# A change to a kernel

A Trainium2 kernel in Tile for eight cores. Each change is traced through the code before it is run; then its result is given, and at the end why.

## The inputs

From the reference program:

~~~python
D_MODEL = 1024
BATCH = 1
SEQ = 256
DEPTH = 2
GRID_W = 64
CTX_LEN = 256
NA_HEADS = 8
NA_HEAD_DIM = 64
NA_WIDTH = NA_HEADS * NA_HEAD_DIM
NA_KR_MAX = 8
NA_KC = 16
SC_WIDTH = D_MODEL - NA_WIDTH
SC_CONV_W = 3
IN_WIDTH = 3 * NA_WIDTH + 3 * SC_WIDTH
CONF_CONV_W = 31
N_EXPERTS = 16
N_GROUPS = 4
EXPERTS_PER_GROUP = N_EXPERTS // N_GROUPS
TOP_K = 2
EXPERT_FF = 512
N_EVEN = (DEPTH + 1) // 2
N_ODD = DEPTH // 2
EPS = 1e-6
kernel_name = "hybrid_natten_shortconv_conformer_grouped_moe_dit"
SPLITS = [NA_WIDTH, 2 * NA_WIDTH, 3 * NA_WIDTH, 3 * NA_WIDTH + SC_WIDTH, 3 * NA_WIDTH + 2 * SC_WIDTH]
_drawn_inputs = setup_float32
def setup_float32(seed: int = 0) -> dict:
    key = jax.random.key(0)
    ks = iter(jax.random.split(key, 32))
    nrm = lambda shape, s: jax.random.normal(next(ks), shape, jnp.float32) * s
    d = D_MODEL
    return {
        "x": nrm((BATCH, SEQ, d), 1.0),
        "c": nrm((BATCH, d), 1.0),
        "ctx": nrm((BATCH, CTX_LEN, d), 1.0),
        "c_ctx": nrm((d,), 1.0),
        "norm1_g": 1.0 + nrm((DEPTH, d), 0.02),
        "norm2_g": 1.0 + nrm((DEPTH, d), 0.02),
        "w_mod": nrm((DEPTH, d, 6 * d), 0.5 * d ** -0.5),
        "b_mod": nrm((DEPTH, 6 * d), 0.02),
        "na_w_in": nrm((N_EVEN, d, IN_WIDTH), d ** -0.5),
        "na_rpb": nrm((N_EVEN, NA_HEADS, 2 * NA_KR_MAX - 1, 2 * NA_KC - 1), 0.02),
        "sc_conv_w": nrm((N_EVEN, SC_CONV_W, SC_WIDTH), SC_CONV_W ** -0.5),
        "ab_w_out": nrm((N_EVEN, d, d), d ** -0.5),
        "cf_pw1_w": nrm((N_ODD, d, 2 * d), d ** -0.5),
        "cf_pw1_b": nrm((N_ODD, 2 * d), 0.02),
        "cf_dw_w": nrm((N_ODD, CONF_CONV_W, d), CONF_CONV_W ** -0.5),
        "cf_dw_b": nrm((N_ODD, d), 0.02),
        "cf_ln_g": 1.0 + nrm((N_ODD, d), 0.02),
        "cf_ln_b": nrm((N_ODD, d), 0.02),
        "cf_pw2_w": nrm((N_ODD, d, d), d ** -0.5),
        "cf_pw2_b": nrm((N_ODD, d), 0.02),
        "router_w": nrm((d, N_EXPERTS), d ** -0.5),
        "router_b": nrm((N_EXPERTS,), 0.01),
        "moe_w1": nrm((DEPTH, N_EXPERTS, d, EXPERT_FF), d ** -0.5),
        "moe_w3": nrm((DEPTH, N_EXPERTS, d, EXPERT_FF), d ** -0.5),
        "moe_w2": nrm((DEPTH, N_EXPERTS, EXPERT_FF, d), EXPERT_FF ** -0.5),
        "final_g": 1.0 + nrm((d,), 0.02),
    }
def setup_float32(seed=0):
    import zlib
    import numpy as np
    out = dict(_drawn_inputs(seed))
    spreads = {}
    factors = {'na_rpb': 64.0,
     'cf_pw1_b': 5.407,
     'cf_ln_g': 16.992,
     'cf_ln_b': 7.218,
     'cf_pw2_b': 13.894,
     'final_g': 8.093}
    for name, (base, spread) in spreads.items():
        noise = np.random.default_rng([zlib.crc32(name.encode()), seed]).standard_normal(out[name].shape)
        drawn = base * np.exp(spread * noise) if base else spread * noise
        out[name] = __import__('jax').numpy.asarray(drawn.astype(out[name].dtype))
    for name, factor in factors.items():
        out[name] = (out[name] * factor).astype(out[name].dtype)
    return out
def setup_inputs():
    return {k: jnp.asarray(v).astype(jnp.bfloat16) for k, v in setup_float32(0).items()}
~~~

## The kernel

This version passes the check below. Parts that the changes do not touch are left out, as marked.

~~~python
import numpy as np
import ml_dtypes
import concourse.bass as bass
from concourse import mybir
from concourse.expressions import smax, smin
BF = mybir.dt.bfloat16
F32 = mybir.dt.float32
I32 = mybir.dt.int32
ALU = mybir.AluOpType
AF = mybir.ActivationFunctionType
AX = mybir.AxisListType
RG = [list(range(8))]
EPS = 1e-6
D = 1024
CAP = 128
def input_shard_spec():
    a = ("core_a", "core_b", "hbm")
    return {
        "na_rpb": (None, a, None, None),
        "sc_conv_w": (None, None, a),
        "ab_w_out": (None, None, a),
        "cf_dw_w": (None, None, a),
        "cf_dw_b": (None, a),
        "cf_pw2_w": (None, None, a),
        "cf_pw2_b": (None, a),
    }
def host_consts():
    ident = np.eye(128, dtype=np.float32)
# ... lines 29 to 38 left out
    v01 = np.tile(valid, (2, 4))
    vneg = (v01 - 1.0) * 30000.0
    upper = upper + 1024.0 * ident
    iota = np.tile(np.arange(128, dtype=np.float32), (128, 1))
    bf = np.concatenate([ident, flip, upper, ones, v01, vneg, iota], axis=1)
    return bf.astype(ml_dtypes.bfloat16)
def kernel(tc, ins, outs):
    nc = tc.nc
    V, S, G, T, SP = nc.vector, nc.scalar, nc.gpsimd, nc.tensor, nc.sync
    pid = nc.partition_id()
    cbf_d = nc.inline_tensor(host_consts(), name="kconst_bf")
    with tc.sbuf_pool(name="sb", bufs=1) as p, tc.psum_pool(name="pa", bufs=4) as pa, \
            tc.psum_pool(name="pb", bufs=2) as pb, tc.psum_pool(name="pss", bufs=2) as pss:
        def bank(pool, tag, dt=F32):
            return pool.tile([128, 512 if dt == F32 else 1024], dt, name=tag + ("f" if dt == F32 else "h"), tag=tag)
        def A4(dt=F32):
            return bank(pa, "a", dt)
        def B2(dt=F32):
            return bank(pb, "b", dt)
        def SM(dt=F32):
            return bank(pss, "s", dt)
        shared = {"abR": "R1", "pay4R": "R1", "pay8R": "R1", "sq": "sq", "sq4": "sq", "sq5": "sq", "sq8": "sq",
                  "pay5R": "payR", "tg": "PT", "gcs": "rbc", "us": "sgm", "early_a": "w1_1", "early_b": "w3_1", "early_c": "w2_1"}
        def sb(shape, dt, name):
            base = name[2:] if name[:2] in ("M0", "M1", "O0", "O1") and name[2:] != "x1" else name
            return p.tile(shape, dt, name=name, tag=shared.get(base, base))
        def wait_for(dma, inst):
            tc.add_manual_dep(dma.ins, inst.ins.name, mybir.DependencyInfo(mybir.DependencyClass.Sync, mybir.DependencyReason.DATA), reason="load window")
# ... lines 67 to 81 left out
        S.dma_start(out=kb[:, 0:128], in_=cbf_d[:, 0:128])
        S.dma_start(out=ct[0:8, :], in_=ins["c"].rearrange("a (k d) -> (a k) d", d=128))
        S.dma_start(out=ct[8:16, :], in_=ins["c_ctx"].rearrange("(k d) -> k d", d=128))
        SP.dma_start(out=xin[:, 0:2, :], in_=ins["x"][0].rearrange("(i p) d -> p i d", p=128))
        SP.dma_start(out=wmA, in_=ins["w_mod"][0].rearrange("(k p) n -> p k n", p=128)[:, :, bass.ds(pid * 256, 256)])
        SP.dma_start(out=xin[:, 2:4, :], in_=ins["ctx"][0].rearrange("(i p) d -> p i d", p=128))
        pr1 = sb([128, 128], BF, "pr1")
        S.dma_start(out=pr1[0:16, :], in_=ins["norm1_g"].rearrange("l (k d) -> (l k) d", d=128))
        S.dma_start(out=pr1[16:32, :], in_=ins["norm2_g"].rearrange("l (k d) -> (l k) d", d=128))
        S.dma_start(out=pr1[32:128, :], in_=ins["b_mod"].rearrange("l (k d) -> (l k) d", d=128))
# ... lines 92 to 98 left out
        small = [(pr3[60:63, 64:128], ins["sc_conv_w"][0]), (pr3[28:44, 0:64], dw[0:31:2, 0:64]), (pr3[28:43, 64:128], dw[1:31:2, 0:64]),
                 (pr3[44:59, 0:64], dw[1:31:2, 64:128]), (pr3[44:60, 64:128], dw[0:31:2, 64:128]),
                 (pr3[0:8, :], ins["cf_ln_g"].rearrange("a (k d) -> (a k) d", d=128)), (pr3[8:16, :], ins["cf_ln_b"].rearrange("a (k d) -> (a k) d", d=128)),
                 (pr3[16:24, :], ins["final_g"].rearrange("(k d) -> k d", d=128)), (pr3[24:25, :], ins["cf_pw1_b"][0:1, bass.ds(pid * 128, 128)]),
                 (pr3[25:26, :], ins["cf_pw1_b"][0:1, bass.ds(pid * 128 + 1024, 128)]), (pr3[26:27, :], ins["cf_dw_b"][0:1, :]), (pr3[27:28, :], ins["cf_pw2_b"][0:1, :])]
        small += [(rwo[:], ins["router_w"][bass.ds(pid * 128, 128), :]), (rbr[:], ins["router_b"].rearrange("(a e) -> a e", a=1))]
        for o, i_ in small[0:6]:
            G.dma_start(out=o, in_=i_)
# ... lines 107 to 116 left out
        def load_projections(gate):
            for s in (0, 1, 2, 4, 5, 3):
                d = SP.dma_start(out=win[:, :, s, :], in_=ins["na_w_in"][0].rearrange("(k p) n -> p k n", p=128)[:, :, bass.ds(s * 512 + pid * 64, 64)])
                wait_for(d, gate)
            SP.dma_start(out=kb[:, 128:1152], in_=cbf_d[:, 128:1152])
            rp = ins["na_rpb"][0, 0, 0, 0:1]
            for t in range(2):
                for rr in range(2):
                    r = 2 * t + rr
                    ap = bass.AP(tensor=rp.tensor, offset=(7 - r) * 31 - 48, ap=[[1, 64], [31, 4], [1, 64]])
                    SP.dma_start(out=braw[rr * 64:rr * 64 + 64, t, :].rearrange("p (a b) -> p a b", a=4), in_=ap)
            wmb = ins["w_mod"][0].rearrange("(k p) n -> p k n", p=128)
            big = [(wmB[:, h * 4:h * 4 + 4], wmb[:, h * 4:h * 4 + 4, bass.ds(pid * 512 + 2048, 512)]) for h in range(2)]
            big += [(wout[0:64], ins["ab_w_out"][0][0:512].rearrange("(k p) n -> p k n", p=64)), (wout[64:128], ins["ab_w_out"][0][512:1024].rearrange("(k p) n -> p k n", p=64))]
            for o, i_ in big:
                SP.dma_start(out=o, in_=i_)
            SP.dma_start(out=rw[:], in_=ins["router_w"].rearrange("(k p) e -> p k e", p=128))
        moe_w = {}
        def weight(nm, l):
            if (nm, l) not in moe_w:
                moe_w[nm, l] = sb([128, 2, 4, 1024] if nm == "w2" else [128, 2, 8, 512], BF, f"{nm}_{l}")
            return moe_w[nm, l]
        wmC = sb([128, 8, 768], BF, "wmC")
        pw1 = sb([128, 8, 256], BF, "pw1")
        pw2 = sb([128, 8, 128], BF, "pw2")
        def ex(name, l, e):
            t = ins[name][l]
            return t[bass.ds(pid + 8 * e, 1)].rearrange("a r n -> (a r) n").rearrange("(k p) n -> p k n", p=128)
        def up_chunk(l, e, hf, j):
            sn = ("w1", "w3")[j]
            nm = "moe_" + sn
            return lambda: SP.dma_start(out=weight(sn, l)[:, e, :, hf * 256:hf * 256 + 256], in_=ex(nm, l, e)[:, :, hf * 256:hf * 256 + 256])
        def dn_chunk(l, e, n):
            return lambda: SP.dma_start(out=weight("w2", l)[:, e, :, n * 512:n * 512 + 512], in_=ex("moe_w2", l, e)[:, :, n * 512:n * 512 + 512])
        def moe_chunks(l):
            return [up_chunk(l, e, hf, j) for e in range(2) for hf in range(2) for j in range(2)] + [dn_chunk(l, e, n) for e in range(2) for n in range(2)]
        wm1 = ins["w_mod"][1].rearrange("(k p) n -> p k n", p=128)
        pwv = ins["cf_pw1_w"][0].rearrange("(k p) n -> p k n", p=128)
        c_mod1 = lambda: SP.dma_start(out=wmC[:, :, 0:256], in_=wm1[:, :, bass.ds(pid * 256, 256)])
        c_mod2 = [(lambda h: lambda: SP.dma_start(out=wmC[:, h * 4:h * 4 + 4, 256:768], in_=wm1[:, h * 4:h * 4 + 4, bass.ds(pid * 512 + 2048, 512)]))(h) for h in range(2)]
        c_pw1 = [(lambda h: lambda: SP.dma_start(out=pw1[:, :, h * 128:h * 128 + 128], in_=pwv[:, :, bass.ds(pid * 128 + h * 1024, 128)]))(h) for h in (1, 0)]
        c_pw2 = lambda: SP.dma_start(out=pw2[:], in_=ins["cf_pw2_w"][0].rearrange("(k p) n -> p k n", p=128))
        m0, m1c = moe_chunks(0), moe_chunks(1)
        plan = [m0[0:2], m0[2:4], m0[4:12] + [c_mod1] + c_pw1, c_mod2[:1], c_mod2[1:] + [c_pw2] + m1c[0:3], m1c[3:5], m1c[5:7], m1c[7:], []]
        def window(i, inst):
            for f in plan[i]:
                d = f()
                if inst is not None:
                    wait_for(d, inst)
        ident = kb[:, 0:128]
        flip = kb[:, 128:256]
        upper = kb[:, 256:384]
        onesb = kb[:, 384:512]
        v01 = kb[:, 512:768]
        vneg = kb[:, 768:1024]
        iota = iota2 = kb[:, 1024:1152]
        kf = sb([128, 128], F32, "kf")
        V.tensor_copy(kf[:], ident)
        identf = kf[:]
        id2 = sb([128, 64], BF, "id2")
        V.tensor_tensor(id2[:], ident[:, 0:64], ident[:, 64:128], op=ALU.add)
        epst = sb([128, 1], F32, "epst")
        V.memset(epst[:], EPS)
        def exchange(pairs, pattern, mode, stream=None):
            with tc.collective(replica_groups=RG, shared_outs=[d for d, _ in pairs], sems=len(pairs), stream=stream) as cc:
                incs = [cc.remote_dma_broadcast_einops(d, s_, remote_sem=sem, **{mode: pattern}) for (d, s_), sem in zip(pairs, cc.sems)]
                for (d, _), sem, inc in zip(pairs, cc.sems, incs):
                    cc.wait_inc(sem, inc, acquire=[d])
        def allgather(*pairs, stream=None):
            exchange(pairs, "R p f -> S p R f", "repeat", stream)
        def alltoall(*pairs):
            exchange(pairs, "R p S f -> S p R f", "rearrange")
        gates, hooks = {}, {}
        def follow(inst, prev):
            tc.add_manual_dep(inst.ins, prev.ins.name, mybir.DependencyInfo(mybir.DependencyClass.NoSync, mybir.DependencyReason.SCHED_ONLY), reason="issue order")
            return inst
        def table(name, after):
            follow(S.preload_act_table_set(name), after)
        LNEXP, SILU = "natural_log_exp_and_others", "silu_and_others"
        def rstd_of(ss, n, name, scale=1.0 / D):
            ln = sb([128, n], F32, name + "_ln")
            S.activation(ln[:], ss, AF.Ln, bias=epst[:], scale=scale)
            rs = sb([128, n], F32, name + "_rs")
            hooks["exp"] = S.activation(rs[:], ln[:], AF.Exp, scale=-0.5)
            return rs
        def warm(n, prev, dst, cols=512):
            for _ in range(n):
                m = T.matmul(dst[:, 0:cols], zer[:, 0:128], zer[:, 0:cols], start=True, stop=True)
                if prev is not None:
                    follow(m, prev)
            return m
        wt = A4()
        warm(7, None, wt)
        ctp = SM(BF)
        ctt = T.transpose(ctp[:, 0:16], ct[:], ident[0:16, 0:16])
        cte = sb([128, 16], F32, "cte")
        hooks["cte"] = S.activation(cte[:], ctp[:, 0:16], AF.Exp, scale=-1.0)
        V.tensor_scalar(cte[:], cte[:], 1e30, 1.0, op0=ALU.min, op1=ALU.add)
        V.reciprocal(cte[:], cte[:])
        sT = sb([128, 8, 2], BF, "sT")
        hooks["sT"] = V.tensor_tensor(sT[:].rearrange("p k v -> p v k"), ctp[:, 0:16].rearrange("p (v k) -> p v k", v=2), cte[:].rearrange("p (v k) -> p v k", v=2), op=ALU.mult)
        def modmm(w, nb, v, name, c0=0, stream=None, prev=None, prevc=None):
            ps = SM()
            for b in range(nb):
                for k in range(8):
                    mm = T.matmul(ps[:, b * v:b * v + v], w[:, k, c0 + b * 128:c0 + b * 128 + 128], sT[:, k, 0:v], start=(k == 0), stop=(k == 7))
                    if prev is not None:
                        follow(mm, prev)
            hooks["gemv"] = mm
            loc = sb([128, nb * v], F32, name + "_l")
            gates[name] = V.tensor_copy(loc[:], ps[:, 0:nb * v])
            if prevc is not None:
                follow(gates[name], prevc)
            al = sb([128, 8, nb * v], F32, name + "_a")
            allgather((al[:], loc[:]), stream=stream)
# ... lines 232 to 237 left out
        window(0, None)
        qkx, qkc = B2(), B2()
        prp = SM(BF)
        lprp = follow(T.transpose(prp[:, 0:128], pr1[:], ident), warm(3, hooks["gemv"], qkx))
        prm = sb([128, 128], F32, "prm")
        prmc = S.copy(prm[:], prp[:, 0:128])
        def g1n(l):
            return prm[:, l * 8:l * 8 + 8]
        def g2n(l):
            return prm[:, 16 + l * 8:24 + l * 8]
        def bm(l, c):
            return prm[:, 32 + l * 48 + c * 8:40 + l * 48 + c * 8]
        ssx = sb([128, 4], F32, "ssx")
        def square(i, prev):
            if i % 2 == 0:
                q = S.activation(xn[:, i, :], xin[:, i, :], AF.Square, accum_out=ssx[:, i:i + 1])
            else:
                q = V.scalar_tensor_tensor(xn[:, i, :], xin[:, i, :], 1.0, xin[:, i, :], op0=ALU.mult, op1=ALU.mult, accum_out=ssx[:, i:i + 1])
            return follow(q, prev)
        def normx(i, prev):
            return follow(V.tensor_scalar(xn[:, i, :], xin[:, i, :], rsx[i // 2][:, i % 2:i % 2 + 1], None, op0=ALU.mult), prev)
# ... lines 259 to 276 left out
        def pe(inst):
            nonlocal ordered
            if ordered is not None:
                follow(inst, ordered)
            ordered = inst
            return inst
# ... lines 283 to 321 left out
        follow(V.tensor_tensor(bmask, braw, v01.unsqueeze(1).to_broadcast([128, 2, 256]), op=ALU.mult), kx)
        V.tensor_tensor(bmask, bmask, vneg.unsqueeze(1).to_broadcast([128, 2, 256]), op=ALU.add)
# ... lines 324 to 355 left out
        PT = sb([128, 4, 256], BF, "PT")
        def normalise(t):
            V.reciprocal(rsums[t][:], rsums[t][:])
            V.tensor_scalar(prob[:, t], prob[:, t], rsums[t][:], None, op0=ALU.mult)
            pt = A4(BF)
            for kt in range(4):
                last = T.transpose(pt[:, kt * 128:kt * 128 + 128], prob[:, t, kt * 128:kt * 128 + 128], ident)
            return pt, last
# ... lines 364 to 387 left out
        def biased(m, l, c, name):
            t = sb([128, 8], F32, name)
            V.tensor_tensor(t[:], m, bm(l, c), op=ALU.add)
            return t
        def own(t, name, prev=None):
            o = sb([128, 1], F32, name)
            c = V.tensor_copy(o[:], t[:, bass.ds(pid, 1)])
            if prev is not None:
                follow(c, prev)
            return o
        def scaled(m, l, c, g, name):
            t = biased(m, l, c, name)
            V.scalar_tensor_tensor(t[:], t[:], 1.0, g, op0=ALU.add, op1=ALU.mult)
            return t
# ... lines 402 to 410 left out
        def layer_consts(l, m, prev=None):
            n = f"L{l}"
            d = dict()
            def seq(inst):
                if d.get("last") is not None:
                    follow(inst, d["last"])
                d["last"] = inst
            d["last"] = prev
            def bias(c, nm):
                t = sb([128, 8], F32, nm)
                seq(V.tensor_tensor(t[:], m[:, (c - 2) * 8:(c - 2) * 8 + 8], bm(l, c), op=ALU.add))
                return t
            def pick(t, nm):
                o = sb([128, 1], F32, nm)
                seq(V.tensor_copy(o[:], t[:, bass.ds(pid, 1)]))
                return o
# ... lines 427 to 433 left out
            seq(V.tensor_scalar(d["arw"][:], rwf[:], d["A2o"][:], None, op0=ALU.mult))
            d["g2o"] = pick(g2, n + "g2o")
            shh = sb([128, 8], BF, n + "shh")
            seq(V.tensor_copy(shh[:], d["sh2"][:]))
            def token_bias(prev_pe, prev_v):
                cp = SM()
                for k in range(8):
                    mm = T.matmul(cp[:, 0:16], shh[:, k:k + 1].to_broadcast([128, 128]), rw[:, k, :], start=(k == 0), stop=(k == 7))
                    if prev_pe is not None:
                        follow(mm, prev_pe)
                ctok = sb([128, 16], F32, n + "ctok")
                c = V.tensor_copy(ctok[:], cp[:, 0:16])
                if prev_v is not None:
                    follow(c, prev_v)
                d["ctok"], d["gate"] = ctok, c
            d["token_bias"] = token_bias
            return d
        dj = sb([128, 32, 64], BF, "dj")
        def diagonals(a, b, prev):
            for j in range(a, b):
                follow(V.tensor_scalar(dj[:, j, :], id2[:], pm3[:, 28 + j:29 + j], None, op0=ALU.mult), prev)
        def out_stage(l, yps, res, d, win_i):
            n = f"O{l}"
            x1 = sb([128, 256], F32, n + "x1")
            xa = sb([128, 256], BF, n + "xa")
            sq = sb([128, 256], BF, n + "sq")
            for t in range(2):
                c = slice(t * 128, t * 128 + 128)
                V.scalar_tensor_tensor(x1[:, c], yps[t], d["g1o"][:], res[:, c], op0=ALU.mult, op1=ALU.add)
                S.activation(sq[:, c], x1[:, c], AF.Square)
                V.tensor_scalar(xa[:, c], x1[:, c], d["A2o"][:], None, op0=ALU.mult)
# ... lines 465 to 471 left out
            for i in range(2):
                ltr = T.transpose(tp[:, i * 128:i * 128 + 128], xa[:, i * 128:i * 128 + 128], ident)
            d["token_bias"](ltr, stc)
            d["ltr"] = ltr
            pay = sb([128, 256], BF, n + "pay")
            rdy = S.copy(pay[:], tp[:, 0:256])
            stR = sb([128, 8, 34], F32, n + "stR")
            payR = sb([128, 8, 256], BF, n + "payR")
            allgather((stR[:], st[:]), (payR[:], pay[:]))
            window(win_i, d["gate"])
            return x1, payR, stR
        def moe(l, payR, stR, d, res, win_i, mid=None):
            n = f"M{l}"
            first = A4()
            warm(16 if l == 0 else 24, d["ltr"], first)
            red = sb([128, 2, 17], F32, n + "red")
            V.reduce_sum(red[:].rearrange("p a b -> p (a b)"), stR[:].rearrange("p r f -> p f r"), axis=AX.X)
            rs = rstd_of(red[:, :, 16], 2, n + "rs")
            lg = sb([128, 2, 16], F32, n + "lg")
            for i in range(2):
                V.scalar_tensor_tensor(lg[:, i], red[:, i, 0:16], rs[:, i:i + 1], d["ctok"][:], op0=ALU.mult, op1=ALU.add)
            sc = sb([128, 2, 16], F32, n + "sc")
            table(SILU, S.activation(sc[:], lg[:], AF.Exp, scale=-1.0))
            V.tensor_scalar(sc[:], sc[:], 1e30, 1.0, op0=ALU.min, op1=ALU.add)
            V.reciprocal(sc[:], sc[:])
            sel = sb([128, 2, 16], F32, n + "sel")
            V.tensor_tensor(sel[:], sc[:], rb[:].unsqueeze(1).to_broadcast([128, 2, 16]), op=ALU.add)
            P = sb([128, 2, 4, 4, 4], F32, n + "P")
            for i in range(2):
                V.tensor_tensor(P[:, i], sc[:, i].rearrange("p (g e) -> p g e", g=4).unsqueeze(2).to_broadcast([128, 4, 4, 4]), rbx[:], op=ALU.add)
            V.tensor_tensor(P[:].rearrange("p i g a b -> p (i g a) b"), P[:].rearrange("p i g a b -> p (i g a) b"),
                            sel[:].rearrange("p i e -> p (i e)").unsqueeze(2).to_broadcast([128, 32, 4]), op=ALU.add)
            rm = sb([128, 2, 16], F32, n + "rm")
            V.reduce_max(rm[:].rearrange("p i e -> p (i e)"), P[:].rearrange("p i g a b -> p (i g a) b"), axis=AX.X)
            gm = sb([128, 2], F32, n + "gm")
            V.reduce_max(gm[:], rm[:], axis=AX.X)
            mask = sb([128, 2, 16], F32, n + "mask")
            V.tensor_tensor(mask[:], rm[:], gm[:].unsqueeze(2).to_broadcast([128, 2, 16]), op=ALU.is_ge)
            mko = sb([128, 2, 2], BF, n + "mko")
            V.tensor_copy(mko[:].unsqueeze(3), mask[:].rearrange("p i (h r) -> p i h r", h=2)[:, :, :, bass.ds(pid, 1)])
            mkb = sb([128, 2, 16], BF, n + "mkb")
            V.tensor_copy(mkb[:], mask[:])
            pp = SM()
            T.matmul(pp[:, 0:2], upper, mko[:, 0, :], start=True, stop=True)
            T.matmul(pp[:, 2:4], upper, mko[:, 1, :], start=True, stop=False)
            T.matmul(pp[:, 2:4], onesb, mko[:, 0, :], start=False, stop=True)
            T.matmul(pp[:, 4:6], onesb, mko[:, 0, :], start=True, stop=False)
            lpp = T.matmul(pp[:, 4:6], onesb, mko[:, 1, :], start=False, stop=True)
            cp = SM()
            for i in range(2):
                lcp = follow(T.matmul(cp[:, 0:16], onesb, mkb[:, i], start=(i == 0), stop=(i == 1)), lpp)
            warm(3, lcp, first)
            ci = sb([1, 2], I32, n + "ci")
            pos = sb([128, 2, 2], F32, n + "pos")
            V.tensor_scalar(pos[:].rearrange("p i e -> p (i e)"), pp[:, 0:4], -1024.0, None, op0=ALU.add)
            sg = sb([128, 2, 2, 128], BF, n + "sg")
            for e in range(2):
                for i in range(2):
                    lsg = V.tensor_scalar(sg[:, i, e], iota, pos[:, i, e:e + 1], rs[:, i:i + 1], op0=ALU.is_equal, op1=ALU.mult)
            V.tensor_scalar(ci[:], pp[0:1, 4:6], 16.0, 128.0, op0=ALU.max, op1=ALU.min)
            top = sb([1, 1], I32, n + "top")
            follow(V.reduce_max(top[:], cp[0:1, 0:16], axis=AX.X), lsg)
            hg = sb([128, 2, 8, 128], BF, n + "hg")
            shape = [T.shape_register(2 * l + e) for e in range(2)]
            act = sb([128, 2, 4, 128], BF, n + "act")
            yc = sb([128, 2, 1024], BF, n + "yc")
            def gather(e):
                for kk in range(2):
                    ps = first if e + kk == 0 else A4()
                    for k4 in range(4):
                        for i in range(2):
                            lastg = T.matmul(ps[:, k4 * 128:k4 * 128 + 128], payR[:, kk * 4 + k4, i * 128:i * 128 + 128], sg[:, i, e], start=(i == 0), stop=(i == 1))
                    if kk == 0:
                        hooks["hg"] = V.tensor_tensor(hg[:, e, 0:4], ps[:].rearrange("p (a b) -> p a b", a=4), d["sh2"][:, 0:4].unsqueeze(2).to_broadcast([128, 4, 128]), op=ALU.add)
                    else:
                        for k4 in range(4):
                            k = 4 + k4
                            S.activation(hg[:, e, k], ps[:, k4 * 128:k4 * 128 + 128], AF.Identity, bias=d["sh2"][:, k:k + 1])
                return lastg
            def up(e, hf):
                ps = A4()
                for f in range(2):
                    for (w, o) in ((weight("w1", l), 0), (weight("w3", l), 256)):
                        for k in range(8):
                            fo = (hf * 2 + f) * 128
                            o_, m_ = ps[:, o + f * 128:o + f * 128 + 128], hg[:, e, k]
                            if k > 0:
                                o_, m_ = o_.shape_from_register(shape[e]), m_.shape_from_register(shape[e])
                            mm = T.matmul(o_, w[:, e, k, fo:fo + 128], m_, start=(k == 0), stop=(k == 7))
                            follow(mm, ms)
                si = sb([128, 256], F32, n + f"si{hf}")
                last = S.activation(si[:], ps[:, 0:256], AF.Silu)
                prod = V.tensor_tensor(act[:, e, hf * 2:hf * 2 + 2].rearrange("p a b -> p (a b)"), si[:], ps[:, 256:512], op=ALU.mult)
                hooks["prod"] = prod
                return last
            lastg = gather(0)
            if l == 0:
                diagonals(0, 12, hooks["hg"])
            cnt = [T.value_load(ci[0:1, e:e + 1], min_val=16, max_val=128) for e in range(2)]
            ms = T.move_shape(shape, [[(1, c)] for c in cnt])
            follow(ms, lastg)
            up(0, 0)
            gather(1)
            hg1 = hooks["hg"]
            up(0, 1)
            up(1, 0)
            last = up(1, 1)
            table(LNEXP, last)
            if l == 0:
                diagonals(12, 20, hooks["prod"])
            ws = sb([128, 2, 16], F32, n + "ws")
            V.tensor_tensor(ws[:], mask[:], sc[:], op=ALU.mult)
            wsum = sb([128, 2], F32, n + "wsum")
            V.reduce_sum(wsum[:], ws[:], axis=AX.X)
            V.reciprocal(wsum[:], wsum[:])
            gt = sb([128, 2, 2], F32, n + "gt")
            V.tensor_tensor(gt[:].unsqueeze(3), ws[:].rearrange("p i (h r) -> p i h r", h=2)[:, :, :, bass.ds(pid, 1)],
                            wsum[:].unsqueeze(2).unsqueeze(3).to_broadcast([128, 2, 2, 1]), op=ALU.mult)
            gs = sb([128, 2, 2, 128], BF, n + "gs")
            gtp = B2(BF)
            for i in range(2):
                for e in range(2):
                    g_ = V.tensor_scalar(gs[:, i, e], iota, pos[:, i, e:e + 1], gt[:, i, e:e + 1], op0=ALU.is_equal, op1=ALU.mult)
                    follow(g_, hg1)
                    T.transpose(gtp[:, e * 256 + i * 128:e * 256 + i * 128 + 128], gs[:, i, e], ident)
            gT = sb([128, 2, 256], BF, n + "gT")
            V.tensor_copy(gT[:].rearrange("p e t -> p (e t)"), gtp[:, 0:512])
            for e in range(2):
                for nn in range(2):
                    ps = A4()
                    for f in range(4):
                        lastd = T.matmul(ps[:], act[:, e, f], weight("w2", l)[:, e, f, nn * 512:nn * 512 + 512], start=(f == 0), stop=(f == 3))
                    if e == 1 and nn == 1:
                        S.copy(yc[:, e, 512:800], ps[:, 0:288])
                        V.tensor_copy(yc[:, e, 800:1024], ps[:, 288:512])
                    elif nn == 0:
                        S.copy(yc[:, e, 0:512], ps[:])
                    else:
                        ycv = V.tensor_copy(yc[:, e, 512:1024], ps[:])
                        if l == 0:
                            diagonals(20, 32, ycv)
                if e == 1 and mid is not None:
                    mid(lastd)
            def second_pass(sums):
                V.tensor_scalar(pos[:], pos[:], -float(CAP), None, op0=ALU.add)
                tp2 = A4(BF)
                for i in range(2):
                    for e in range(2):
                        V.tensor_scalar(sg[:, i, e], iota2, pos[:, i, e:e + 1], rs[:, i:i + 1], op0=ALU.is_equal, op1=ALU.mult)
                        V.tensor_scalar(gs[:, i, e], iota2, pos[:, i, e:e + 1], gt[:, i, e:e + 1], op0=ALU.is_equal, op1=ALU.mult)
                        T.transpose(tp2[:, e * 256 + i * 128:e * 256 + i * 128 + 128], gs[:, i, e], ident)
                V.tensor_copy(gT[:].rearrange("p e t -> p (e t)"), tp2[:, 0:512])
                for kk in range(4):
                    pg = A4()
                    for k2 in range(2):
                        for i in range(2):
                            T.matmul(pg[:, k2 * 256:k2 * 256 + 256], payR[:, kk * 2 + k2, i * 128:i * 128 + 128], sg[:, i].rearrange("p e s -> p (e s)"), start=(i == 0), stop=(i == 1))
                    for k2 in range(2):
                        k = kk * 2 + k2
                        V.tensor_scalar(hg[:, :, k], pg[:, k2 * 256:k2 * 256 + 256].rearrange("p (e s) -> p e s", e=2), d["sh2"][:, k:k + 1], None, op0=ALU.add)
                for e in range(2):
                    p1, p3 = A4(), A4()
                    for k in range(8):
                        T.matmul(p1[:], hg[:, e, k], weight("w1", l)[:, e, k], start=(k == 0), stop=(k == 7))
                    for k in range(8):
                        T.matmul(p3[:], hg[:, e, k], weight("w3", l)[:, e, k], start=(k == 0), stop=(k == 7))
                    for hf in range(2):
                        c = slice(hf * 256, hf * 256 + 256)
                        si = sb([128, 256], F32, n + f"si{hf}")
                        lsi = S.activation(si[:], p1[:, c], AF.Silu)
                        V.tensor_tensor(yc[:, e, c], si[:], p3[:, c], op=ALU.mult)
                    pt = A4(BF)
                    for f in range(4):
                        T.transpose(pt[:, f * 128:f * 128 + 128], yc[:, e, f * 128:f * 128 + 128], ident)
                    V.tensor_copy(act[:, e].rearrange("p f s -> p (f s)"), pt[:, 0:512])
                    for nn in range(2):
                        pd = A4()
                        for f in range(4):
                            T.matmul(pd[:], act[:, e, f], weight("w2", l)[:, e, f, nn * 512:nn * 512 + 512], start=(f == 0), stop=(f == 3))
                        V.tensor_copy(yc[:, e, nn * 512:nn * 512 + 512], pd[:])
                table(LNEXP, lsi)
                for kk in range(4):
                    pd = A4()
                    for k2 in range(2):
                        k = kk * 2 + k2
                        for e in range(2):
                            T.matmul(pd[:, k2 * 256:k2 * 256 + 256], yc[:, e, k * 128:k * 128 + 128], gT[:, e], start=(e == 0), stop=(e == 1))
                    for t in range(2):
                        V.tensor_copy(a2i[t][:, kk * 2:kk * 2 + 2], pd[:].rearrange("p (k t c) -> p k t c", k=2, t=2)[:, :, t])
                alltoall((hg[:, 0], a2i[0][:]), (hg[:, 1], a2i[1][:]))
                for r in range(8):
                    T.matmul(sums, ident, hg[:, :, r], start=(r == 0), stop=(r == 7))
                V.scalar_tensor_tensor(res[:], sums, d["g2o"][:], res[:], op0=ALU.mult, op1=ALU.add)
            a2i = [sb([128, 8, 128], BF, n + f"a2i{t}") for t in range(2)]
            a2o = [sb([128, 8, 128], BF, n + f"a2o{t}") for t in range(2)]
            for t in range(2):
                for kk in range(2):
                    ps = A4()
                    for k4 in range(4):
                        k = kk * 4 + k4
                        for e in range(2):
                            lsc = T.matmul(ps[:, k4 * 128:k4 * 128 + 128], yc[:, e, k * 128:k * 128 + 128], gT[:, e, t * 128:t * 128 + 128], start=(e == 0), stop=(e == 1))
                    o = a2i[t][:, kk * 4:kk * 4 + 4].rearrange("p a b -> p (a b)")
                    S.copy(o[:, 0:288], ps[:, 0:288])
                    rdy = V.tensor_copy(o[:, 288:512], ps[:, 288:512])
            alltoall((a2o[0][:], a2i[0][:]), (a2o[1][:], a2i[1][:]))
            window(win_i, rdy)
            sums = [B2(), B2()]
            warm(3, lsc, sums[0])
            most = nc.values_load(top[0:1, 0:1], min_val=0, max_val=256)
            with tc.If(most > CAP, preferred_fallthrough_block=False):
                second_pass(sums[0][:, 128:384])
            for t in range(2):
                for r in range(8):
                    T.matmul(sums[t][:, 0:128], ident, a2o[t][:, r, :], start=(r == 0), stop=(r == 7))
            return [sums[t][:, 0:128] for t in range(2)]
        def chan_sum(dst, src):
            for i in range(2):
                m = T.matmul(dst[:, i:i + 1], src[:, i * 128:i * 128 + 128], onesb[:, 0:1], start=True, stop=True)
            return m
        lay0 = layer_consts(0, modB[:].rearrange("p r b -> p (r b)"), p2)
        yps = [B2(), B2()]
        for t in range(2):
            for k in range(8):
                T.matmul(yps[t][:, 0:128], wout[:, k, :], abR[:, t, k, :], start=(k == 0), stop=(k == 7))
        x1, payR, stR = out_stage(0, [y[:, 0:128] for y in yps], xres[:], lay0, 2)
        c1 = {}
        def early_mod(prev):
            m = modmm(wmC, 2, 1, "modC1", stream="mod", prev=prev)
            m = m[:].rearrange("p r b -> p (r b)")
            c1["sh1b"] = biased(m[:, 0:8], 1, 0, "sh1b")
            c1["A1b"] = scaled(m[:, 8:16], 1, 1, g1n(1), "A1b")
            c1["A1bo"] = own(c1["A1b"], "A1bo")
        m0s = moe(0, payR, stR, lay0, x1, 3, early_mod)
        sh1b, A1bo = c1["sh1b"], c1["A1bo"]
        fgo = own(fg, "fgo", hooks["prod"])
# ... lines 708 to 715 left out
        for t in range(2):
            c = slice(t * 128, t * 128 + 128)
            V.scalar_tensor_tensor(x2[:, c], m0s[t], lay0["g2o"][:], x1[:, c], op0=ALU.mult, op1=ALU.add)
            V.tensor_scalar(pay4[:, t], x2[:, c], A1bo[:], None, op0=ALU.mult)
            S.activation(sq[:, c], x2[:, c], AF.Square)
# ... lines 721 to 733 left out
        ss4 = sb([128, 2], F32, "ss4")
        V.reduce_sum(ss4[:], st4R[:].rearrange("p r f -> p f r"), axis=AX.X)
        rs4 = rstd_of(ss4[:], 2, "rs4")
        pag = [B2() for _ in range(2)]
        def bcast(v, dst):
            for i in range(2):
                m = T.matmul(dst[:, i * 128:i * 128 + 128], v[:, i:i + 1].to_broadcast([128, 128]), identf, start=True, stop=True)
            return m
        def pw1mm(h):
            for k in range(8):
                last = T.matmul(pag[h][:, 0:256].rearrange("p (t c) -> p t c", t=2), pw1[:, k, h * 128:h * 128 + 128], pay4R[:, :, k], start=(k == 0), stop=(k == 7))
            return last
# ... lines 746 to 757 left out
        V.scalar_tensor_tensor(uw[0:64, 0, 15:271], tg[0:64, 0], cab[0:64, 0:1], sgm[0:64], op0=ALU.add, op1=ALU.mult)
        table(LNEXP, S.copy(uw[64:128, 0, 14:270], uw[0:64, 0, 15:271]))
        V.scalar_tensor_tensor(uw[64:128, 1, 15:271], tg[64:128, 0], cab[64:128, 0:1], sgm[64:128], op0=ALU.add, op1=ALU.mult)
        lastu = V.tensor_copy(uw[0:64, 1, 14:270], uw[64:128, 1, 15:271])
        modC2 = modmm(wmC, 4, 1, "modC2", c0=256, stream="mod", prev=lastp, prevc=lastu)
        cv = B2()
        warm(3, lastp, cv)
        for j in range(16):
# ... lines 766 to 772 left out
        chan_sum(lp5[:, 0:2], vb)
        yps1 = [B2(), B2()]
        warm(5, chan_sum(lp5[:, 2:4], sq5), yps1[0])
        st5 = sb([128, 4], F32, "st5")
# ... lines 777 to 826 left out
            V.scalar_tensor_tensor(x4[:, t], m1s[i], lay1["g2o"][:], x3[:, t], op0=ALU.mult, op1=ALU.add)
# ... lines 828 to 846 left out
~~~

## The check

Each version is built for the chip and then run in the instruction-level simulator with its race detector on. The run must end, and the outputs must be finite and agree with the reference within bounds. A version can fail by a data race, a semaphore race, a deadlock, NaN or inf, wrong values, a read of memory that it has not written, or a refusal by the build. The simulator fills memory that was never written with NaN and refuses most reads of bytes that still belong to an earlier tile. Tile gives a tile its slot at its first write; tiles of one tag take their slots in the order in which the code first writes them, while other ready work may be reordered; a deadlock over slots is found when the kernel is built.

## Change 1, to the kernel above

~~~diff
--- before.py
+++ after.py
@@ -157,7 +157,7 @@
         c_pw1 = [(lambda h: lambda: SP.dma_start(out=pw1[:, :, h * 128:h * 128 + 128], in_=pwv[:, :, bass.ds(pid * 128 + h * 1024, 128)]))(h) for h in (1, 0)]
         c_pw2 = lambda: SP.dma_start(out=pw2[:], in_=ins["cf_pw2_w"][0].rearrange("(k p) n -> p k n", p=128))
         m0, m1c = moe_chunks(0), moe_chunks(1)
-        plan = [m0[0:2], m0[2:4], m0[4:12] + [c_mod1] + c_pw1, c_mod2[:1], c_mod2[1:] + [c_pw2] + m1c[0:3], m1c[3:5], m1c[5:7], m1c[7:], []]
+        plan = [m0[0:2], m0[2:4], m0[4:12] + [c_mod1] + c_pw1, c_mod2[:1], c_mod2[1:] + [c_pw2] + m1c[0:3], m1c[3:5], m1c[5:6], m1c[6:], []]
         def window(i, inst):
             for f in plan[i]:
                 d = f()
@@ -522,19 +522,91 @@
                 lcp = follow(T.matmul(cp[:, 0:16], onesb, mkb[:, i], start=(i == 0), stop=(i == 1)), lpp)
             warm(3, lcp, first)
             ci = sb([1, 2], I32, n + "ci")
+            top = sb([1, 1], I32, n + "top")
             pos = sb([128, 2, 2], F32, n + "pos")
             V.tensor_scalar(pos[:].rearrange("p i e -> p (i e)"), pp[:, 0:4], -1024.0, None, op0=ALU.add)
             sg = sb([128, 2, 2, 128], BF, n + "sg")
+            lci = V.tensor_scalar(ci[:], pp[0:1, 4:6], 16.0, 128.0, op0=ALU.max, op1=ALU.min)
+            ltop = follow(V.reduce_max(top[:], cp[0:1, 0:16], axis=AX.X), lci)
             for e in range(2):
                 for i in range(2):
-                    lsg = V.tensor_scalar(sg[:, i, e], iota, pos[:, i, e:e + 1], rs[:, i:i + 1], op0=ALU.is_equal, op1=ALU.mult)
-            V.tensor_scalar(ci[:], pp[0:1, 4:6], 16.0, 128.0, op0=ALU.max, op1=ALU.min)
-            top = sb([1, 1], I32, n + "top")
-            follow(V.reduce_max(top[:], cp[0:1, 0:16], axis=AX.X), lsg)
+                    lsg = follow(V.tensor_scalar(sg[:, i, e], iota, pos[:, i, e:e + 1], rs[:, i:i + 1], op0=ALU.is_equal, op1=ALU.mult), ltop)
+            ws = sb([128, 2, 16], F32, n + "ws")
+            follow(V.tensor_tensor(ws[:], mask[:], sc[:], op=ALU.mult), lsg)
+            wsum = sb([128, 2], F32, n + "wsum")
+            V.reduce_sum(wsum[:], ws[:], axis=AX.X)
+            V.reciprocal(wsum[:], wsum[:])
+            gt = sb([128, 2, 2], F32, n + "gt")
+            V.tensor_tensor(gt[:].unsqueeze(3), ws[:].rearrange("p i (h r) -> p i h r", h=2)[:, :, :, bass.ds(pid, 1)],
+                            wsum[:].unsqueeze(2).unsqueeze(3).to_broadcast([128, 2, 2, 1]), op=ALU.mult)
             hg = sb([128, 2, 8, 128], BF, n + "hg")
-            shape = [T.shape_register(2 * l + e) for e in range(2)]
             act = sb([128, 2, 4, 128], BF, n + "act")
             yc = sb([128, 2, 1024], BF, n + "yc")
+            gs = sb([128, 2, 2, 128], BF, n + "gs")
+            gT = sb([128, 2, 256], BF, n + "gT")
+            a2i = [sb([128, 8, 128], BF, n + f"a2i{t}") for t in range(2)]
+            a2o = [sb([128, 8, 128], BF, n + f"a2o{t}") for t in range(2)]
+            def second_pass():
+                sg2 = a2o[0][:, 0:4].rearrange("p (i e) s -> p i e s", i=2)
+                gs2 = a2o[0][:, 4:8].rearrange("p (i e) s -> p i e s", i=2)
+                pos2 = sb([128, 2, 2], F32, n + "pos2")
+                V.tensor_scalar(pos2[:], pos[:], -float(CAP), None, op0=ALU.add)
+                tp2 = B2(BF)
+                banks = [A4() for _ in range(3)]
+                turn = iter(range(100))
+                def A():
+                    return banks[next(turn) % 3]
+                for i in range(2):
+                    for e in range(2):
+                        V.tensor_scalar(sg2[:, i, e], iota2, pos2[:, i, e:e + 1], rs[:, i:i + 1], op0=ALU.is_equal, op1=ALU.mult)
+                        V.tensor_scalar(gs2[:, i, e], iota2, pos2[:, i, e:e + 1], gt[:, i, e:e + 1], op0=ALU.is_equal, op1=ALU.mult)
+                        T.transpose(tp2[:, e * 256 + i * 128:e * 256 + i * 128 + 128], gs2[:, i, e], ident)
+                V.tensor_copy(gT[:].rearrange("p e t -> p (e t)"), tp2[:, 0:512])
+                for kk in range(4):
+                    pg = A()
+                    for k2 in range(2):
+                        for i in range(2):
+                            T.matmul(pg[:, k2 * 256:k2 * 256 + 256], payR[:, kk * 2 + k2, i * 128:i * 128 + 128], sg2[:, i].rearrange("p e s -> p (e s)"), start=(i == 0), stop=(i == 1))
+                    for k2 in range(2):
+                        k = kk * 2 + k2
+                        V.tensor_scalar(hg[:, :, k], pg[:, k2 * 256:k2 * 256 + 256].rearrange("p (e s) -> p e s", e=2), d["sh2"][:, k:k + 1], None, op0=ALU.add)
+                for e in range(2):
+                    p1, p3 = A(), A()
+                    for k in range(8):
+                        T.matmul(p1[:], hg[:, e, k], weight("w1", l)[:, e, k], start=(k == 0), stop=(k == 7))
+                    for k in range(8):
+                        T.matmul(p3[:], hg[:, e, k], weight("w3", l)[:, e, k], start=(k == 0), stop=(k == 7))
+                    for hf in range(2):
+                        c = slice(hf * 256, hf * 256 + 256)
+                        si = sb([128, 256], F32, n + f"si{hf}")
+                        S.activation(si[:], p1[:, c], AF.Silu)
+                        V.tensor_tensor(yc[:, e, c], si[:], p3[:, c], op=ALU.mult)
+                    pt = tp2
+                    for f in range(4):
+                        T.transpose(pt[:, f * 128:f * 128 + 128], yc[:, e, f * 128:f * 128 + 128], ident)
+                    V.tensor_copy(act[:, e].rearrange("p f s -> p (f s)"), pt[:, 0:512])
+                    for nn in range(2):
+                        pd = A()
+                        for f in range(4):
+                            T.matmul(pd[:], act[:, e, f], weight("w2", l)[:, e, f, nn * 512:nn * 512 + 512], start=(f == 0), stop=(f == 3))
+                        V.tensor_copy(yc[:, e, nn * 512:nn * 512 + 512], pd[:])
+                for kk in range(4):
+                    pd = A()
+                    for k2 in range(2):
+                        k = kk * 2 + k2
+                        for e in range(2):
+                            T.matmul(pd[:, k2 * 256:k2 * 256 + 256], yc[:, e, k * 128:k * 128 + 128], gT[:, e], start=(e == 0), stop=(e == 1))
+                    for t in range(2):
+                        V.tensor_copy(a2i[t][:, kk * 2:kk * 2 + 2], pd[:].rearrange("p (k t c) -> p k t c", k=2, t=2)[:, :, t])
+                alltoall((hg[:, 0], a2i[0][:]), (hg[:, 1], a2i[1][:]))
+                part = A()
+                for r in range(8):
+                    T.matmul(part[:, 0:256], ident, hg[:, :, r], start=(r == 0), stop=(r == 7))
+                V.scalar_tensor_tensor(res[:], part[:, 0:256], d["g2o"][:], res[:], op0=ALU.mult, op1=ALU.add)
+            most = nc.values_load(top[0:1, 0:1], min_val=0, max_val=256)
+            with tc.If(most > CAP, preferred_fallthrough_block=False):
+                second_pass()
+            shape = [T.shape_register(2 * l + e) for e in range(2)]
             def gather(e):
                 for kk in range(2):
                     ps = first if e + kk == 0 else A4()
@@ -579,22 +651,12 @@
             table(LNEXP, last)
             if l == 0:
                 diagonals(12, 20, hooks["prod"])
-            ws = sb([128, 2, 16], F32, n + "ws")
-            V.tensor_tensor(ws[:], mask[:], sc[:], op=ALU.mult)
-            wsum = sb([128, 2], F32, n + "wsum")
-            V.reduce_sum(wsum[:], ws[:], axis=AX.X)
-            V.reciprocal(wsum[:], wsum[:])
-            gt = sb([128, 2, 2], F32, n + "gt")
-            V.tensor_tensor(gt[:].unsqueeze(3), ws[:].rearrange("p i (h r) -> p i h r", h=2)[:, :, :, bass.ds(pid, 1)],
-                            wsum[:].unsqueeze(2).unsqueeze(3).to_broadcast([128, 2, 2, 1]), op=ALU.mult)
-            gs = sb([128, 2, 2, 128], BF, n + "gs")
             gtp = B2(BF)
             for i in range(2):
                 for e in range(2):
                     g_ = V.tensor_scalar(gs[:, i, e], iota, pos[:, i, e:e + 1], gt[:, i, e:e + 1], op0=ALU.is_equal, op1=ALU.mult)
                     follow(g_, hg1)
                     T.transpose(gtp[:, e * 256 + i * 128:e * 256 + i * 128 + 128], gs[:, i, e], ident)
-            gT = sb([128, 2, 256], BF, n + "gT")
             V.tensor_copy(gT[:].rearrange("p e t -> p (e t)"), gtp[:, 0:512])
             for e in range(2):
                 for nn in range(2):
@@ -612,58 +674,6 @@
                             diagonals(20, 32, ycv)
                 if e == 1 and mid is not None:
                     mid(lastd)
-            def second_pass(sums):
-                V.tensor_scalar(pos[:], pos[:], -float(CAP), None, op0=ALU.add)
-                tp2 = A4(BF)
-                for i in range(2):
-                    for e in range(2):
-                        V.tensor_scalar(sg[:, i, e], iota2, pos[:, i, e:e + 1], rs[:, i:i + 1], op0=ALU.is_equal, op1=ALU.mult)
-                        V.tensor_scalar(gs[:, i, e], iota2, pos[:, i, e:e + 1], gt[:, i, e:e + 1], op0=ALU.is_equal, op1=ALU.mult)
-                        T.transpose(tp2[:, e * 256 + i * 128:e * 256 + i * 128 + 128], gs[:, i, e], ident)
-                V.tensor_copy(gT[:].rearrange("p e t -> p (e t)"), tp2[:, 0:512])
-                for kk in range(4):
-                    pg = A4()
-                    for k2 in range(2):
-                        for i in range(2):
-                            T.matmul(pg[:, k2 * 256:k2 * 256 + 256], payR[:, kk * 2 + k2, i * 128:i * 128 + 128], sg[:, i].rearrange("p e s -> p (e s)"), start=(i == 0), stop=(i == 1))
-                    for k2 in range(2):
-                        k = kk * 2 + k2
-                        V.tensor_scalar(hg[:, :, k], pg[:, k2 * 256:k2 * 256 + 256].rearrange("p (e s) -> p e s", e=2), d["sh2"][:, k:k + 1], None, op0=ALU.add)
-                for e in range(2):
-                    p1, p3 = A4(), A4()
-                    for k in range(8):
-                        T.matmul(p1[:], hg[:, e, k], weight("w1", l)[:, e, k], start=(k == 0), stop=(k == 7))
-                    for k in range(8):
-                        T.matmul(p3[:], hg[:, e, k], weight("w3", l)[:, e, k], start=(k == 0), stop=(k == 7))
-                    for hf in range(2):
-                        c = slice(hf * 256, hf * 256 + 256)
-                        si = sb([128, 256], F32, n + f"si{hf}")
-                        lsi = S.activation(si[:], p1[:, c], AF.Silu)
-                        V.tensor_tensor(yc[:, e, c], si[:], p3[:, c], op=ALU.mult)
-                    pt = A4(BF)
-                    for f in range(4):
-                        T.transpose(pt[:, f * 128:f * 128 + 128], yc[:, e, f * 128:f * 128 + 128], ident)
-                    V.tensor_copy(act[:, e].rearrange("p f s -> p (f s)"), pt[:, 0:512])
-                    for nn in range(2):
-                        pd = A4()
-                        for f in range(4):
-                            T.matmul(pd[:], act[:, e, f], weight("w2", l)[:, e, f, nn * 512:nn * 512 + 512], start=(f == 0), stop=(f == 3))
-                        V.tensor_copy(yc[:, e, nn * 512:nn * 512 + 512], pd[:])
-                table(LNEXP, lsi)
-                for kk in range(4):
-                    pd = A4()
-                    for k2 in range(2):
-                        k = kk * 2 + k2
-                        for e in range(2):
-                            T.matmul(pd[:, k2 * 256:k2 * 256 + 256], yc[:, e, k * 128:k * 128 + 128], gT[:, e], start=(e == 0), stop=(e == 1))
-                    for t in range(2):
-                        V.tensor_copy(a2i[t][:, kk * 2:kk * 2 + 2], pd[:].rearrange("p (k t c) -> p k t c", k=2, t=2)[:, :, t])
-                alltoall((hg[:, 0], a2i[0][:]), (hg[:, 1], a2i[1][:]))
-                for r in range(8):
-                    T.matmul(sums, ident, hg[:, :, r], start=(r == 0), stop=(r == 7))
-                V.scalar_tensor_tensor(res[:], sums, d["g2o"][:], res[:], op0=ALU.mult, op1=ALU.add)
-            a2i = [sb([128, 8, 128], BF, n + f"a2i{t}") for t in range(2)]
-            a2o = [sb([128, 8, 128], BF, n + f"a2o{t}") for t in range(2)]
             for t in range(2):
                 for kk in range(2):
                     ps = A4()
@@ -678,9 +688,6 @@
             window(win_i, rdy)
             sums = [B2(), B2()]
             warm(3, lsc, sums[0])
-            most = nc.values_load(top[0:1, 0:1], min_val=0, max_val=256)
-            with tc.If(most > CAP, preferred_fallthrough_block=False):
-                second_pass(sums[0][:, 128:384])
             for t in range(2):
                 for r in range(8):
                     T.matmul(sums[t][:, 0:128], ident, a2o[t][:, r, :], start=(r == 0), stop=(r == 7))
~~~

### Trace

1. The diff, hunk by hunk.
 - `plan`: entry 6 becomes `m1c[5:6]`, entry 7 becomes `m1c[6:]`. Moves one `w1_1` load on the SP queue to the next window.
 - Routing: `top`, `lci` and `ltop` move ahead of the four `sg` writes. `ws`, `wsum`, `gt` move up from after `up(1, 1)`. `gs`, `gT`, `a2i`, `a2o` are created earlier.
 - `second_pass` moves ahead of `gather(0)` together with its `tc.If`. It uses `pos2` (new tag, 16 bytes a partition), views of `a2o[0]` as `sg2`/`gs2`, one `B2(BF)` bank, three `A4` banks in rotation, and `part` in place of `sums`. `table(LNEXP, lsi)` is gone.
 - The old places of `ws`..`gT`, the old `second_pass`, the `a2i`/`a2o` lines and the old `If` are removed.

2. `plan`. `moe_chunks` yields 8 up chunks (0..7) and 4 down chunks (8..11). Layer 1 is now issued as 0:3, 3:5, 5:6, 6:12, so none is lost or doubled. Chunk 6 is e=1, hf=1, j=0, in `w1`. Is any loaded after use? The calls for windows 5 to 8 are left out. The old entry 7 already held chunks 7..11, which the pre-existing `up` and down matmuls of layer 1 read, so that window has to be reached before layer 1's weight reads; chunk 6 joins it. Layer 0's `m0[4:12]` is issued by `window(win_i, d["gate"])` in `out_stage` with `win_i` 2, before `moe(0, ...)`. The early second pass therefore finds every layer-0 load already written in the code. For layer 1 the exact call is unseen.

3. Routing order. `pp[:, 4:6]` is complete at `lpp`; `lci` reads row 0 of it. `cp` is complete after i=1; `ltop` reads it and follows `lci`, and each `sg` write follows `ltop`. Is there a cycle? `lcp` follows `lpp`, both on TensorE, and neither depends on `sg`. The chain is straight. `ws` reads `mask` and `sc`, final after the reciprocal and `is_ge`; nothing writes them later in the function. `gt` reads `ws` and `wsum`, written in the lines just above it. These are ordinary VectorE operands in SBUF.

4. Names the moved function needs: `pos`, `rs`, `gt`, `payR`, `hg`, `act`, `yc`, `gT`, `a2i`, `a2o`, `res`, `d["sh2"]`, `d["g2o"]`. All are bound before the call; `d["g2o"] = pick(g2, n + "g2o")` is in `layer_consts`, printed. `lsi` is no longer referenced, and `last` in `table(LNEXP, last)` still comes from `up(1, 1)`.

5. PSUM tag "a", 4 slots. `first` is written by `warm(16 ...)` and stays live until `gather(0)` reads it out. The pass opens three banks: 1 + 3 = 4. Would a fourth be asked for inside? The old `tp2`, `pt` in A4 are now one B2 bank, and `A()` only rotates. Trips: `pg` uses 0,1,2,0; e=0 has `p1`=1, `p3`=2, `pd`=0,1; e=1 has `p1`=2, `p3`=0, `pd`=1,2; the last four `pd` use 0,1,2,0; `part`=1. `p1` and `p3` never coincide. A reuse of a bank is a further write to the same tile, which Tile orders after the earlier reads. Exactly four slots suffice.

6. Tag "b", 2 slots: `tp2` needs one. For layer 0 both `yps` tiles are consumed in `out_stage` into `x1`. For layer 1 some lines are left out, so whether the caller holds a bank across `moe` is not seen. `tp2` dies with the pass, then `gtp`, then the two `sums`. Tag "s" holds `pp` and `cp`, both read by VectorE before the branch.

7. Accumulation. `pg` has two column ranges of 256 in one bank, each i=0 start, i=1 stop, issued one after the other. The Trainium skill, on PSUM, says a first matmul clears the written-bits of the whole bank and quadrants but not the data; the first range is already finished then, so nothing is lost. `part` covers 256 columns as one group of eight. bf16 transposes into `tp2` are unit step and 128 wide, an even length.

8. Scratch in `a2o[0]`. `a2o[0][:, 0:4]` is 4 by 128, split `(i e)`: sg2[:, 1, 0] is row 2. `sg2[:, i]` flattened is 256 contiguous elements. Rows 4..7 are `gs2`. Are these bytes overwritten by a peer while still read? The peers' writes come with `alltoall((a2o[0][:], ...))`, whose collective names `a2o[0]` in `shared_outs`. The local reads, in the same tile, precede it in the code. Old code put `hg[:, 0]` through the same form after local reads by `up`, so the tile dependency on a shared destination is the ordering mechanism. If the branch is skipped, no scratch was written and the exchange is the first write; the final matmuls read only what it delivers.

9. `hg`, `a2i`, `yc`, `act`, `gT` are now written possibly in the branch, then again outside. Does a main read depend on a branch write? `gather` fills `hg[:, e, 0:4]` and `hg[:, e, 4..7]` for both e; `up` fills `act` (columns beyond the register shape for k>0 still get the k=0 product); `yc` gets 0:512 and 512:1024 for each e; `gT` is fully copied; `a2i[t]` gets 8 blocks. Everything is rewritten, so skipping is safe.

10. If the branch is taken: `pos2` leaves `pos` untouched, needed because `gs` outside still compares with `pos`. `res` gains `g2o * part` before the final sum reads it as `x1`; addition commutes, so the result matches. The branch's `a2i` sends must finish before `S.copy(o[:, 0:288], ...)`; the collective's sources are tile accesses recorded with the branch, so that is Tile's tracked dependency.

11. Do all cores take the same path? `mask` derives from gathered `stR` and common `ctok`; `cp` sums `mkb` over all tokens, with no `pid` in it. The `pid` slice of `mask` goes only to `mko`. So `top` is equal on all eight, and the exchange inside the branch is matched.

12. Waits that lived elsewhere: the first reads of `payR` and the weights may now lie in the branch. Could a skipped branch leave `gather` without its wait? The printed code hands all semaphores to Tile, which schedules an `If` as a unit; the dependencies of `gather` on the allgather and of `up` on the loads exist independently. No line shows them dropped.

13. Tables and registers. `table(SILU, ...)` follows the sigmoid's Exp, `rs` is already formed, and the branch uses only Silu on ScalarE; `up` then uses Silu too, so the missing `table(LNEXP, lsi)` leaves the set right. `shape` is taken after the branch and `move_shape` still precedes its users. The `si0`/`si1` tags are written in the branch, then by `up`, each read at once by `prod`-type multiplies, so slots turn over in order.

14. Weighing. The riskiest new access is the `a2o[0]` scratch against the peers' later writes, closed by `shared_outs=[d for d, _ in pairs]` with `a2o[0]` as the destination. Next is the full use of tag "a", which closes at four. Remaining doubt is the placement of a branch holding a collective before the first waits on weights, and the unseen windows. No fault was found; the forecast is a pass.

Verdict before the run: it passes the check (chance of passing: 77 in 100).

### Result

The version passed the check.

## Why change 1 passed

A near version deadlocked:

~~~text
concourse.bass_interp.DeadlockException: Deadlock detected!
Tile ah_697 (needed by I-694, BassTileConditionalBlock from kernel.py::603) is waiting for a slot of tag 'a' of pool 'pa' (bufs=4); only 1 of that tag's slots is held (by af_594), but this control-flow block can't start until as many are free as its body uses.
If the tiles on a line above must be live at the same time, raise bufs= for their tag or give some of them another tag.
Core 0, ins I-875, InstTensorTensor from kernel.py::613 deadlocked waiting for instruction I-724, InstTensorScalarPtr from kernel.py::568 to complete in instruction I-875
[cut]
~~~

From that version to this one:

~~~diff
--- before.py
+++ after.py
@@ -552,5 +552,9 @@
                 pos2 = sb([128, 2, 2], F32, n + "pos2")
                 V.tensor_scalar(pos2[:], pos[:], -float(CAP), None, op0=ALU.add)
-                tp2 = A4(BF)
+                tp2 = B2(BF)
+                banks = [A4() for _ in range(3)]
+                turn = iter(range(100))
+                def A():
+                    return banks[next(turn) % 3]
                 for i in range(2):
                     for e in range(2):
@@ -560,5 +564,5 @@
                 V.tensor_copy(gT[:].rearrange("p e t -> p (e t)"), tp2[:, 0:512])
                 for kk in range(4):
-                    pg = A4()
+                    pg = A()
                     for k2 in range(2):
                         for i in range(2):
@@ -568,5 +572,5 @@
                         V.tensor_scalar(hg[:, :, k], pg[:, k2 * 256:k2 * 256 + 256].rearrange("p (e s) -> p e s", e=2), d["sh2"][:, k:k + 1], None, op0=ALU.add)
                 for e in range(2):
-                    p1, p3 = A4(), A4()
+                    p1, p3 = A(), A()
                     for k in range(8):
                         T.matmul(p1[:], hg[:, e, k], weight("w1", l)[:, e, k], start=(k == 0), stop=(k == 7))
@@ -578,15 +582,15 @@
                         S.activation(si[:], p1[:, c], AF.Silu)
                         V.tensor_tensor(yc[:, e, c], si[:], p3[:, c], op=ALU.mult)
-                    pt = A4(BF)
+                    pt = tp2
                     for f in range(4):
                         T.transpose(pt[:, f * 128:f * 128 + 128], yc[:, e, f * 128:f * 128 + 128], ident)
                     V.tensor_copy(act[:, e].rearrange("p f s -> p (f s)"), pt[:, 0:512])
                     for nn in range(2):
-                        pd = A4()
+                        pd = A()
                         for f in range(4):
                             T.matmul(pd[:], act[:, e, f], weight("w2", l)[:, e, f, nn * 512:nn * 512 + 512], start=(f == 0), stop=(f == 3))
                         V.tensor_copy(yc[:, e, nn * 512:nn * 512 + 512], pd[:])
                 for kk in range(4):
-                    pd = A4()
+                    pd = A()
                     for k2 in range(2):
                         k = kk * 2 + k2
@@ -596,5 +600,5 @@
                         V.tensor_copy(a2i[t][:, kk * 2:kk * 2 + 2], pd[:].rearrange("p (k t c) -> p k t c", k=2, t=2)[:, :, t])
                 alltoall((hg[:, 0], a2i[0][:]), (hg[:, 1], a2i[1][:]))
-                part = A4()
+                part = A()
                 for r in range(8):
                     T.matmul(part[:, 0:256], ident, hg[:, :, r], start=(r == 0), stop=(r == 7))
~~~

The moved branch could most easily have broken on PSUM slots. It now stands before `gather(0)`, while `first`, a tag "a" bank, is still held from `warm(16 if l == 0 else 24, d["ltr"], first)`, because `gather(0)` has yet to use it.

The message of the near version gives the rule: a control-flow block cannot start until as many slots are free as its body uses. There the body took tag "a" tiles through separate calls: `tp2 = A4(BF)`, `pg = A4()`, `p1, p3 = A4(), A4()`, `pt = A4(BF)`, `pd = A4()`, `part = A4()`. One slot of four was held, by `af_594` (likely `first`), yet the block wanted more than the three free. The holder is released only by work after the block, so neither moves.

`banks = [A4() for _ in range(3)]` with `return banks[next(turn) % 3]` caps the body at three, and `tp2 = B2(BF)` with `pt = tp2` moves the transposes to tag "b". Held plus needed is 1 + 3 = 4, which is `bufs=4`.

The passing kernel used the many `A4()` calls safely because its branch stood after `alltoall` near the function's end, with `first` long consumed; its `sums[0][:, 128:384]` took no tag "a" bank.

On a chip. No chip run of this version is shown, and a pass in the simulator leaves that open.

The trace in hindsight. The forecast was right, and step 5 decided it: `first` plus three banks fill the four slots. Its rotation recounts correctly: `pg` 0,1,2,0; `p1`, `p3` at 1,2 then 2,0; `pd` 0,1 then 1,2; the last four 0,1,2,0; `part` 1.

Step 5 did not state that the whole block's slots must be free before it starts; the message supplies that.

Steps 2 and 6 rested partly on left-out lines (the later windows, the caller's banks for layer 1). The pass settles in the simulator the doubt of step 14 on the branch's place, for the build and for the arm that ran. Which arm ran is not shown, so the pass alone does not settle the `a2o[0]` scratch, which is written only when the branch is taken.

To carry over. When a Tile conditional block moves to a place where a pool slot is still held by a tile used after the block, count the slots its body takes from each tag plus those held against `bufs`.
